# A change to a kernel

A Trainium2 kernel in raw Bass for eight cores. Each change is traced through the code before it is run; then its result is given, and at the end why.

## The inputs

From the reference program:

~~~python
D_MODEL = 1024
BATCH = 1
SEQ = 512
DEPTH = 2
CHUNK = 64
EPS = 1e-6
N_A_LAYERS = DEPTH // 2
N_B_LAYERS = DEPTH - N_A_LAYERS
SSM_EXPAND = 2
D_INNER = SSM_EXPAND * D_MODEL
SSM_HEAD_DIM = 64
N_SSM_HEADS = D_INNER // SSM_HEAD_DIM
N_SSM_GROUPS = 8
HEADS_PER_GROUP = N_SSM_HEADS // N_SSM_GROUPS
D_STATE = 128
SSM_CONV = 4
D_CONV_CH = D_INNER + 2 * N_SSM_GROUPS * D_STATE
D_IN_PROJ = D_INNER + D_CONV_CH + N_SSM_HEADS
ATT_HEAD_DIM = 64
N_Q_HEADS = D_MODEL // ATT_HEAD_DIM
N_KV_HEADS = 4
Q_PER_KV = N_Q_HEADS // N_KV_HEADS
Q_DIM = N_Q_HEADS * ATT_HEAD_DIM
KV_DIM = N_KV_HEADS * ATT_HEAD_DIM
WINDOW = 128
WINDOW_CHUNKS = WINDOW // CHUNK
D_FF = 2816
FFN_CONV = 3
kernel_name = "yoco_mamba2_swa_sink_convffn"
~~~

The reference program's inputs, by name, type and shape, before any split over the cores:

~~~text
x: float32 [1, 512, 1024]
a_norm_pre: float32 [1, 1024]
a_in_proj: float32 [1, 1024, 6176]
a_conv_w: float32 [1, 4, 4096]
a_conv_b: float32 [1, 4096]
a_dt_bias: float32 [1, 32]
a_a_log: float32 [1, 32]
a_d_skip: float32 [1, 32]
a_gate_norm: float32 [1, 2048]
a_out_proj: float32 [1, 2048, 1024]
a_norm_post: float32 [1, 1024]
kv_norm: float32 [1024]
w_kv: float32 [1024, 512]
b_kv: float32 [512]
b_norm_pre: float32 [1, 1024]
w_q: float32 [1, 1024, 1024]
b_q: float32 [1, 1024]
sinks: float32 [1, 16]
w_o: float32 [1, 1024, 1024]
b_o: float32 [1, 1024]
b_norm_post: float32 [1, 1024]
f_norm_pre: float32 [2, 1024]
f_up: float32 [2, 1024, 5632]
f_conv_w: float32 [2, 3, 5632]
f_conv_b: float32 [2, 5632]
f_down: float32 [2, 2816, 1024]
f_norm_post: float32 [2, 1024]
~~~

## The kernel

This version passes the check below. Parts that the changes do not touch are left out, as marked.

~~~python
from contextlib import ExitStack
import numpy as np
import concourse.bass as bass
from concourse import mybir
from concourse.alu_op_type import AluOpType as ALU
F32, F32R = mybir.dt.float32, mybir.dt.float32r
ACT = mybir.ActivationFunctionType
AX_X = mybir.AxisListType.X
EXP_SET = "natural_log_exp_and_others"
P = 128
CORES = 8
DM, SEQ, EPS = 1024, 512, 1e-6
KT = DM // P
DI, NG, NH = 2048, 8, 32
HG = NH // NG
SC = 128
DFF = 2816
# ... lines 18 to 25 stand in the diff
NU = NV + 2
HALO = 4
NC_ = NU + HALO
W0, WC0, V0, Q0T = SEQ - NU, SEQ - NC_, SEQ - NV, SEQ - NQ
L2 = 3 * SC - W0
CS0 = 2 * SC - 1
NCS, CW = SEQ - CS0, W0 - CS0
OUT_K = DI // P
GROUP_SLABS = 6
N_IN = NG * GROUP_SLABS
# ... lines 36 to 46 left out
FIRST_BANKS = (2, 0, 1, 7, 4, 5)
# ... lines 48 to 53 left out
PLACES, _order = [], list(range(RING))
for _n in range(N_SLABS):
# ... lines 56 to 59 left out
    PLACES.append((_place, _held[-1] if _held else None, len(_held) + 1))
    _order.append(_place)
_cols, _n = {}, 0
for _name, _count in (("a_pre", KT), ("a_conv", 4 * 32), ("a_convb", 32), ("a_gate", OUT_K), ("a_post", KT),
                      ("kvn", KT), ("b_kv", 4), ("b_pre", KT), ("b_q", KT), ("b_o", KT), ("b_post", KT),
                      ("f_pre", 2 * KT), ("f_conv", 2 * 3 * 2 * FT), ("f_convb", 2 * 2 * FT), ("f_post", 2 * KT)):
# ... lines 66 to 73 stand in the diff
    def done(self, ins):
        ins.then_inc(self.sem, 1)
        self.n += 1
    def wait(self):
        self.eng.wait_ge(self.sem, self.n)
    def link(self, ins):
        self.done(ins)
        self.wait()
def mid(ap, n):
    p, f = ap.shape
    return ap.rearrange("p (o f) -> p o f", o=1).to_broadcast([p, n, f])
def col(k, name, i):
    return k.par[:, COL[name] + i:COL[name] + i + 1]
# ... lines 87 to 94 stand in the diff
            sp.wait_ge(k.slab_used, N_IN)
        sp.dma_start(k.raw[place], k.d_slabs[n * P:(n + 1) * P, :]).then_inc(k.raw_loaded[place], 16)
    def x_tiles(*tiles):
        for c in tiles:
            sp.dma_start(k.h[:, c, :], k.d_x[:, c, :]).then_inc(k.x_loaded[c], 16)
    sp.dma_start(k.wdt[:, :], k.d_wdt).then_inc(k.wdt_loaded, 16)
    sp.dma_start(k.par[:, :], k.d_par).then_inc(k.par_loaded, 16)
# ... lines 102 to 107 left out
    sp.dma_start(k.hpar[:, :], k.d_hpar).then_inc(k.small_loaded, 16)
    sp.dma_start(k.dtmask[:, :], k.d_dtmask).then_inc(k.small_loaded, 16)
    for half in range(2):
        rows = slice(64 * half, 64 * half + 64)
        sp.dma_start(k.dskip[rows, :], k.d_dskip[half:half + 1, :].to_broadcast([64, 16])).then_inc(k.small_loaded, 16)
    for n in range(3, U0):
        slab(n)
    sp.dma_start(k.nsink[:, :], k.d_sinks.to_broadcast([NQ, 16])).then_inc(k.late_loaded, 16)
    sp.dma_start(k.amask[:, :], k.d_amask).then_inc(k.late_loaded, 16)
    sp.dma_start(k.colmask[:, :], k.d_colmask.to_broadcast([P, NQ])).then_inc(k.late_loaded, 16)
    sp.dma_start(k.rows[:, :], k.d_rows.to_broadcast([OUT, DM])).then_inc(k.late_loaded, 16)
    for n in range(U0, N_SLABS):
        slab(n)
    for half in range(2):
        sp.wait_ge(k.final_done, half + 1)
        t = slice(half * 512, (half + 1) * 512)
        sp.dma_start(k.d_out[:, t], k.down[:, half, :]).then_inc(k.stored, 16)
    sp.wait_ge(k.stored, 32)
def pool_program(k, pool):
    pool.memset(k.ones[:, :], 1.0).then_inc(k.ones_set, 1)
# ... lines 128 to 130 left out
    pool.affine_select(out=k.tri[:, :], in_=k.ones[:, :], compare_op=ALU.is_ge, fill=0.0,
                       base=0, pattern=[[1, P]], channel_multiplier=-1).then_inc(k.consts_ready, 1)
    def add_squares(t, width):
        for c in range(1, KT):
            pool.wait_ge(k.bsq_done, 16 * t + KT + c + 1)
            if c > 1:
# ... lines 137 to 167 stand in the diff
    def weights(n, c, w=P):
        return k.raw[PLACES[n][0]][:, c * w:(c + 1) * w]
    def slab(n, bank, block):
        slab_ready(n)
        for c in range(KT):
            last = block(n, c, bank)
        last.then_inc(k.slab_used, 1)
    def first_slabs(jobs, parts_done, base, also=None, skew=0):
        for step in range(KT + skew * (len(jobs) - 1)):
# ... lines 177 to 180 left out
            for j, (n, bank, block) in enumerate(jobs):
# ... lines 182 to 187 left out
                if c == KT - 1:
                    last.then_inc(k.slab_used, 1)
    pe.wait_ge(k.ones_set, 1)
    pe.wait_ge(k.consts_ready, 2)
    def keep_clock(n, bank=7, at=0):
        for _ in range(n):
            last = pe.matmul(ps[:, bank, at:at + P], k.ones[:, :], k.ones[:, :], start=True, stop=True)
        return last
    def ssd_1(g):
        p = g % 2
        pe.wait_ge(k.xbc_done, g * 4 + 2)
        if g == 0:
            pe.wait_ge(k.z_scaled, 2)
            pe.wait_ge(k.xbc_scaled, 4)
# ... lines 202 to 217 left out
        pe.matmul(ps[:, 3, L2:NU], k.bt[p][:, 3 * SC:], k.ct[p][:, L2:NU], start=True, stop=True).then_inc(k.cb_ready, 1)
    def ssd_2(g):
        pe.wait_ge(k.btok_done, g + 1)
        pe.wait_ge(k.xtok_done, g * 4 + 4)
        pe.wait_ge(k.cbm_done, g + 1)
        for c in range(3):
            out = ps[:, 4, c * 256:(c + 1) * 256] if c < 2 else ps[:, 3, 0:256]
# ... lines 225 to 231 stand in the diff
                last = pe.matmul(ps[r, 5 + j, t], k.xdt[:, c, hh * 64:hh * 64 + 64],
                                 k.csb[g % 2][:, hh, CW + t.start:CW + t.stop], start=True, stop=True)
        last.then_inc(k.ydiag_ready, 1)
    def ssd_4(g):
        pe.wait_ge(k.state_done, g + 1)
        for j, bank in enumerate((7, 4)):
            for c, t in enumerate((slice(0, L2), slice(L2, NU))):
                last = pe.matmul(ps[:, bank, t], k.hst[:, c, j * P:(j + 1) * P], k.ct[g % 2][:, t], start=True, stop=True)
        last.then_inc(k.yoff_ready, 1)
    def ssd_5(g):
        pe.wait_ge(k.gsq_added, g + 1)
        pe.matmul(ps[:, 3, 0:NU], k.ones[:, :], k.gsq[0][:, :], start=True, stop=True).then_inc(k.gate_sums_ready, 1)
    def token_columns():
        pe.wait_ge(k.dtw_done, 1)
        for c in range(4):
            for i, src in enumerate((k.dt_, k.ncs, k.dtw)):
                last = pe.transpose(ps[:, 4, c * 96 + i * NH:c * 96 + (i + 1) * NH], src[:, c * SC:(c + 1) * SC], k.ident[0:NH, 0:NH])
        last.then_inc(k.tok_ready, 1)
    def in_proj_group(G):
        g = G - 1
        for j in range(GROUP_SLABS if G < NG else 2):
            n = G * GROUP_SLABS - 2 + j
            if n < GROUP_SLABS:
                slab(n, FIRST_BANKS[n], window)
                continue
            if G == 1 and j < 5:
                pe.wait_ge(k.xbc_scaled, j - 1)
            elif j < 3:
                pe.wait_ge(k.xbc_scaled, G * 4 + j - 2)
            elif j < 5:
                pe.wait_ge(k.z_scaled, G * 2 + j - 4)
            else:
                pe.wait_ge(k.xbc_scaled, G * 4 + 1)
# ... lines 265 to 293 left out
    for G in range(1, NG + 1):
# ... lines 295 to 299 left out
    def slab_rows(n, src, width, start=False, order=range(KT), free={}):
# ... lines 301 to 466 left out
    for ct in range(CT1):
        if ct >= 3:
            pe.wait_ge(k.u1_done, ct - 2)
        for i in range(4):
# ... lines 471 to 476 left out
            last.then_inc(k.slab_used, 1)
            if n == U1 + 1:
                sum_squares(k.h1sq_done, 3)
    def down_pair(p, ct):
        for e in range(2):
            last = pe.matmul(ps[OUT * e:OUT * e + OUT, 4 + ct, :], k.f1[:, 2 * p + e, :], weights(D1 + 2 * p + e, ct, 512),
                             start=(p == 0), stop=(p == FT // 2 - 1))
            if ct:
                last.then_inc(k.slab_used, 1)
# ... lines 486 to 503 left out
        if ct == 0:
            last.then_inc(k.down_ready, 1)
# ... lines 506 to 520 stand in the diff
        return act.activation(out, out, ACT.Exp, scale=-0.5)
    act.preload_act_table_set(EXP_SET)
# ... lines 523 to 529 stand in the diff
        act.activation(k.hs[:, c, 0, :], k.h[:, c, :], ACT.Copy, scale=col(k, "a_pre", c)).then_inc(k.hi_part_done, 1)
        if c >= 2:
# ... lines 532 to 545 stand in the diff
        act.activation(k.dte[:, :], k.dta[:, :], ACT.Exp, scale=-1.0).then_inc(k.dt_exp, 1)
        act.activation(k.aneg[:, :], k.hpar[:, 1:2], ACT.Exp).then_inc(k.dt_exp, 1)
        tap0(0, 1)
        act.wait_ge(k.dt_u, 1)
        own.link(act.activation(k.dtl[:, :], k.dtu[:, :], ACT.Ln))
        act.activation(k.dtr[:, :], k.dtl[:, :], ACT.Exp, scale=-1.0).then_inc(k.dt_exp, 1)
    def decay_sums():
        act.wait_ge(k.cs_done, 1)
        act.dma_start(k.d_cs, k.cs[:, :]).then_inc(k.cs_stored, 16)
        for c in range(4):
            t = slice(c * SC, (c + 1) * SC)
            act.activation(k.dtw[:, t], k.cs[:, t], ACT.Exp, scale=-1.0, bias=k.cs[:, (c + 1) * SC - 1:(c + 1) * SC]).then_inc(k.dt_exp, 1)
    def load_cs(g):
        if g >= 2:
            act.wait_ge(k.ydiag_ready, g - 1)
        rows = k.d_cs[g * HG:(g + 1) * HG, CS0:SEQ].rearrange("(o h) t -> o h t", o=1)
        act.dma_start(k.csb[g % 2][:, :, :], rows.to_broadcast([P, HG, NCS])).then_inc(k.cs_loaded[g % 2], 16)
    def tap0(G, i):
        tile = (G * 2, G * 2 + 1, G + 16, G + 24)[i]
        if G or i >= 2:
            act.wait_ge(k.xbc_done, G * 4 + i - 1)
        act.wait_ge(k.xbc_scaled, G * 4 + i + 1)
        src, dst = (k.xbc[1][:, HALO:NC_], k.cacc[1][:, 0:NU]) if i == 3 else (k.xbc[i % 2][:, :], k.cacc[i % 2][:, :])
        act.activation(dst, src, ACT.Identity, bias=col(k, "a_convb", tile), scale=col(k, "a_conv", 3 * 32 + tile)).then_inc(k.tap0_done, 1)
    def conv_silu(G, i):
# ... lines 571 to 575 left out
        act.activation(dst, k.cacc[1][:, 0:NU] if i == 3 else k.cacc[i % 2][:, :], ACT.Silu).then_inc(k.xbc_done, 1)
    def exps(g):
        act.wait_ge(k.cs_loaded[g % 2], 16 * (g // 2 + 1))
        if g >= 2:
            act.wait_ge(k.y_done, g * 2 - 2)
        for half in range(2):
            r = slice(64 * half, 64 * half + 64)
            src = k.csb[g % 2][r, :, :].rearrange("p (j e) t -> p e j t", e=2)[:, half, :, CW:NCS]
# ... lines 584 to 592 stand in the diff
            act.wait_ge(k.state_ready, g)
        act.activation(k.btok[:, :, :], ps[:, 7, 0:3 * SC].rearrange("p (c n) -> p c n", c=3), ACT.Copy).then_inc(k.btok_done, 1)
    def gate_copy(g):
# ... lines 596 to 598 left out
        act.activation(k.grstd[:, :], ps[:, 3, 0:NU], ACT.Copy).then_inc(k.gate_copied, 1)
    def gate_rstd(g):
        act.wait_ge(k.gate_copied, g + 1)
        rsqrt(k.grstd[:, :], k.grstd[:, :], scale=1.0 / (DI // NG)).then_inc(k.gate_rstd_done, 1)
    def y_squares(g):
        for j in range(2):
            act.wait_ge(k.y_done, g * 2 + j + 1)
            if j == 0 and g:
# ... lines 607 to 619 stand in the diff
            act.wait_ge(k.z_scaled, g * 2 + j + 1)
            act.activation(k.sz[:, j, :], k.sz[:, j, :], ACT.Silu).then_inc(k.z_done, 1)
        act.preload_act_table_set(EXP_SET)
# ... lines 623 to 626 left out
        if G < NG:
            load_cs(g + 1)
        if g == 0:
            b_tokens(0)
            tap0(1, 0)
            exps(0)
# ... lines 633 to 664 stand in the diff
    gate_copy(NG - 1)
    gate_rstd(NG - 1)
    def mix_squares(t, end, width):
        for m in range(KT):
            if m < KT - 1:
                act.wait_ge(k.mix_ready, (KT - 1) * t + m + 1)
            else:
                act.wait_ge(k.slab_used, end)
            act.activation(k.sqs[:, m, 0:width], ps[:, m, 0:width], ACT.Square).then_inc(k.bsq_done, 1)
        act.wait_ge(k.sq_summed, 2 * t + 1)
        rsqrt(k.rpost[:, 0:width], ps[:, 0, 256:256 + width]).then_inc(k.rstd_done, 1)
    def next_parts(t, name, off, dst, h0, width):
        for c in range(KT):
            act.wait_ge(k.h_done, KT * t + c + 1)
            act.activation(dst[:, c, :], k.h[:, c, h0:SEQ], ACT.Copy, scale=col(k, name, off + c)).then_inc(k.part_done, 1)
            act.activation(k.sqs[:, c, 0:width], k.h[:, c, h0:SEQ], ACT.Square).then_inc(k.bsq_done, 1)
        act.wait_ge(k.sq_summed, 2 * t + 2)
        rsqrt(k.rpre[:, 0:width], ps[:, 7, 0:width]).then_inc(k.rstd_done, 1)
    mix_squares(0, U0, NU)
    next_parts(0, "f_pre", 0, k.hs0, W0, NU)
    for p in range(FT):
# ... lines 686 to 689 left out
        for v in range(2):
            tile = p + v * FT
            act.activation(k.cv[q][:, v, :], k.u[q][:, v, 2:NU], ACT.Identity, bias=col(k, "f_convb", tile),
                           scale=col(k, "f_conv", 2 * 2 * FT + tile)).then_inc(k.ftap0_done, 1)
# ... lines 694 to 707 left out
    def exp_scores(u):
        act.wait_ge(k.nmax_done, u + 1)
        for i in range(4):
            act.activation(k.probs[u][:, i, :], k.probs[u][:, i, :], ACT.Exp, bias=k.nmax[u][:, i:i + 1],
                           scale=CH ** -0.5, accum_out=k.psum_[u][:, i:i + 1])
# ... lines 713 to 743 left out
    for ct in range(CT1):
# ... lines 745 to 748 left out
        for i in range(4):
            tile = 2 * ct + i % 2 + (i // 2) * FT
            last = act.activation(k.cv1[q][:, i, :], k.u1[q][:, i, 2:NQ], ACT.Identity,
                                  bias=col(k, "f_convb", 2 * FT + tile), scale=col(k, "f_conv", (3 + 2) * 2 * FT + tile))
# ... lines 753 to 756 left out
    def low_half(half):
        if half == 0:
            act.wait_ge(k.down_ready, 1)
        else:
            act.wait_ge(k.slab_used, N_SLABS)
        act.activation(k.lowd[:, half, :], ps[OUT:2 * OUT, 4 + half, :], ACT.Copy).then_inc(k.lowd_done, 1)
# ... lines 763 to 771 left out
def dve_program(k, dve):
    ps = k.ps
    own = Steps(dve, k.dve_own)
    dve.memset(k.eps[:, :], EPS).then_inc(k.eps_set, 1)
    dve.wait_ge(k.wdt_hi_done, 1)
    dve.tensor_tensor(k.wdt_lo[:, :], k.wdt[:, :], k.wdt_hi[:, :], ALU.subtract).then_inc(k.wdt_lo_done, 1)
    dve.wait_ge(k.par_loaded, 16)
    for c in range(KT):
        dve.wait_ge(k.hi_part_done, c + 1)
        dve.scalar_tensor_tensor(out=k.hs[:, c, 1, :], in0=k.h[:, c, :], scalar=col(k, "a_pre", c), in1=k.hs[:, c, 0, :],
                                 op0=ALU.mult, op1=ALU.subtract).then_inc(k.lo_part_done, 1)
        dve.wait_ge(k.sq_done, c + 1)
        if c == 0:
            dve.tensor_copy(k.acc[:, :], k.sq[0][:, :]).then_inc(k.sq_added, 1)
        else:
            dve.wait_ge(k.sq_added, c)
            dve.tensor_tensor(k.acc[:, :], k.acc[:, :], k.sq[c % 2][:, :], ALU.add).then_inc(k.sq_added, 1)
    dve.wait_ge(k.rstd_done, 1)
    def scale_xbc(G, i):
        dve.wait_ge(k.slab_used, G * GROUP_SLABS + i + 1)
        if G or i >= 2:
            dve.wait_ge(k.conv_done, G * 4 + i - 1)
            dve.wait_ge(k.tap0_done, G * 4 + i - 1)
        bank = (2, 0, 1, 2)[i] if G else FIRST_BANKS[i]
# ... lines 796 to 804 stand in the diff
        tile = (G * 2, G * 2 + 1, G + 16, G + 24)[i]
        acc, u = k.cacc[i % 2], k.xbc[i % 2]
        dve.wait_ge(k.xbc_scaled, G * 4 + i + 1)
        dve.wait_ge(k.tap0_done, G * 4 + i + 1)
        for s in (1, 2, 3):
            src, dst = (u[:, HALO - s:NC_ - s], acc[:, 0:NU]) if i == 3 else (u[:, 0:SEQ - s], acc[:, s:SEQ])
            ins = dve.scalar_tensor_tensor(out=dst, in0=src, scalar=col(k, "a_conv", (3 - s) * 32 + tile), in1=dst,
                                           op0=ALU.mult, op1=ALU.add)
            if s < 3:
                own.link(ins)
            else:
                ins.then_inc(k.conv_done, 1)
    def scale_z(g, j):
# ... lines 818 to 828 stand in the diff
        conv(0, 0)
        scale_xbc(0, 1)
        dve.wait_ge(k.dt_exp, 1)
        dve.tensor_scalar(k.dtu[:, :], k.dte[:, :], 1.0, None, ALU.add).then_inc(k.dt_u, 1)
        dve.wait_ge(k.dt_u, 1)
        own.link(dve.tensor_scalar(k.dta[:, :], k.dtu[:, :], -1.0, None, ALU.add))
        own.link(dve.tensor_tensor(k.dte[:, :], k.dte[:, :], k.dta[:, :], ALU.subtract))
    def decay_steps():
        dve.wait_ge(k.dt_exp, 3)
        own.link(dve.tensor_tensor(k.dte[:, :], k.dte[:, :], k.dtr[:, :], ALU.mult))
        own.link(dve.tensor_tensor(k.dte[:, :], k.dte[:, :], k.dtl[:, :], ALU.add))
        own.link(dve.scalar_tensor_tensor(out=k.dt_[:, :], in0=k.dtx[:, :], scalar=0.0, in1=k.dte[:, :], op0=ALU.max, op1=ALU.add))
        own.link(dve.tensor_tensor(k.dt_[:, :], k.dt_[:, :], k.dtmask[:, :], ALU.mult))
        own.link(dve.tensor_scalar(k.dta[:, :], k.dt_[:, :], k.aneg[:, :], -1.0, ALU.mult, ALU.mult))
        for c in range(4):
            t = slice(c * SC, (c + 1) * SC)
            own.done(dve.tensor_tensor_scan(out=k.cs[:, t], data0=k.ones[0:NH, :], data1=k.dta[:, t], initial=0.0,
                                            op0=ALU.mult, op1=ALU.add))
        own.wait()
        dve.tensor_scalar(k.ncs[:, :], k.cs[:, :], -1.0, None, ALU.mult).then_inc(k.cs_done, 1)
    def dt_columns():
        dve.wait_ge(k.dt_exp, 7)
        dve.wait_ge(k.cs_done, 1)
        dve.tensor_tensor(k.dtw[:, :], k.dtw[:, :], k.dt_[:, :], ALU.mult).then_inc(k.dtw_done, 1)
    def token_columns():
        dve.wait_ge(k.tok_ready, 1)
# ... lines 855 to 872 stand in the diff
        if g:
            dve.wait_ge(k.ydiag_ready, g)
        for j in range(2):
            dve.wait_ge(k.xtok_ready, g * 2 + j + 1)
            for dst, i, c0, n in ((k.xdt, 0, 2, 2), (k.xdd, 2, 0, 3)):
                h0 = g * HG + 2 * j
                w = tokv[:, c0:c0 + n, i, h0:h0 + 2].rearrange("p c (h o) -> p c h o", o=1)
                dve.tensor_tensor(dst[:, :, j * P:(j + 1) * P].rearrange("p c (h d) -> p c h d", h=2),
                                  ps[:, 5 + j, c0 * SC:(c0 + n) * SC].rearrange("p (c h d) -> p c h d", c=n, h=2),
# ... lines 882 to 890 stand in the diff
        if g:
            dve.wait_ge(k.yoff_ready, g)
        for c in (1, 2):
            w = k.dec[g % 2][:, :, c - 1:c].to_broadcast([P, HG, 64])
            before = ps[:, 4, 0:256] if c == 1 else k.hst[:, 0, :]
            own.link(dve.tensor_tensor(k.htmp[:, :].rearrange("p (h d) -> p h d", h=HG),
                                       before.rearrange("p (h d) -> p h d", h=HG), w, ALU.mult))
            added = ps[:, 4, 256:512] if c == 1 else ps[:, 3, 0:256]
            ins = dve.tensor_tensor(k.hst[:, c - 1, :], k.htmp[:, :], added, ALU.add)
# ... lines 900 to 903 left out
    def ssd_4(g):
        dve.wait_ge(k.ydiag_ready, g + 1)
        for j in range(2):
# ... lines 907 to 915 left out
            dve.tensor_tensor(k.yg[:, tile % 4, :], k.yt[j][:, :], k.sz[:, j, :], ALU.mult).then_inc(k.y_done, 1)
    def add_gate_squares(g):
        dve.wait_ge(k.gsq_done, g * 2 + 2)
        dve.tensor_tensor(k.gsq[0][:, :], k.gsq[0][:, :], k.gsq[1][:, :], ALU.add).then_inc(k.gsq_added, 1)
    def norm_y(g):
        dve.wait_ge(k.gate_rstd_done, g + 1)
# ... lines 922 to 932 stand in the diff
            dt_columns()
            scale_xbc(1, 0)
            token_columns()
        x_tokens(g)
        ssd_1(g)
# ... lines 938 to 946 stand in the diff
                scale_xbc(G, 0)
                conv(G, 0)
        ssd_3(g)
# ... lines 950 to 955 stand in the diff
            conv(G, 1)
            scale_xbc(G, 2)
            if g:
                add_gate_squares(g)
# ... lines 960 to 965 stand in the diff
    conv(0, 1)
    scale_xbc(0, 2)
# ... lines 968 to 970 left out
    for G in range(1, NG + 1):
# ... lines 972 to 974 left out
    def boundary(t, w_post, off, h0, width):
# ... lines 976 to 982 left out
        for c in range(KT):
            own.wait()
            dve.tensor_tensor(k.h[:, c, h0:SEQ], k.h[:, c, h0:SEQ], k.mix[:, c, 0:width], ALU.add).then_inc(k.h_done, 1)
# ... lines 986 to 989 left out
    def f_product(p):
# ... lines 991 to 993 left out
        dve.tensor_tensor(k.f0[:, p, :], k.cv[q][:, 0, :], k.cv[q][:, 1, :], ALU.mult).then_inc(k.f_prod_done, 1)
    for p in range(FT):
        q, b = p % 2, 2 * (p % 3)
        dve.wait_ge(k.slab_used, U0 + 2 * p + 2)
        dve.tensor_tensor(k.u[q][:, :, :], ps[:, b:b + 2, 0:NU], mid(k.rpre[:, 0:NU], 2), ALU.mult).then_inc(k.u_done, 1)
# ... lines 999 to 1001 left out
        for s in (1, 2):
            for v in range(2):
# ... lines 1004 to 1008 left out
                ins = dve.scalar_tensor_tensor(out=k.cv[q][:, v, :], in0=k.u[q][:, v, 2 - s:NU - s], scalar=w, in1=k.cv[q][:, v, :],
# ... lines 1010 to 1038 left out
        for i, bank in enumerate(SCORE_BANKS[u]):
# ... lines 1040 to 1045 left out
        own.link(dve.scalar_tensor_tensor(out=k.nmax[u][:, :], in0=k.rmax[u][:, :], scalar=-(CH ** -0.5), in1=sink, op0=ALU.mult, op1=ALU.min))
# ... lines 1047 to 1106 left out
    for ct in range(CT1):
# ... lines 1108 to 1115 left out
        for s in (1, 2):
            if s == 2:
                own.wait()
            for i in range(4):
                tile = 2 * ct + i % 2 + (i // 2) * FT
                ins = dve.scalar_tensor_tensor(out=k.cv1[q][:, i, :], in0=k.u1[q][:, i, 2 - s:NQ - s],
# ... lines 1122 to 1127 left out
    for half in range(2):
        dve.wait_ge(k.lowd_done, half + 1)
        dve.tensor_tensor(k.down[:, half, :], ps[0:OUT, 4 + half, :], k.lowd[:, half, :], ALU.add).then_inc(k.down_done, 1)
# ... lines 1131 to 1133 left out
    dve.tensor_tensor(k.ss[:, 2:3], k.ss[:, 0:1], k.ss[:, 1:2], ALU.add).then_inc(k.ss_added, 1)
    dve.wait_ge(k.residual_ready, 1)
    dve.wait_ge(k.rcol_done, 3)
    own.wait()
    for half in range(2):
        dve.scalar_tensor_tensor(out=k.down[:, half, :], in0=k.outw[:, half, :], scalar=k.rcol[:, 0:1], in1=ps[0:OUT, 6 + half, :],
                                 op0=ALU.mult, op1=ALU.add).then_inc(k.final_done, 1)
def trunk(nc, d_x, d_slabs, d_wdt, d_par, d_hpar, d_dskip, d_sinks, d_rows, d_dtmask, d_amask, d_colmask, d_out):
# ... lines 1142 to 1146 left out
    with ExitStack() as ctx:
        def sb(stack, name, shape, dt=F32):
            return stack.enter_context(nc.sbuf_tensor(name, shape, dt))
        def two(stack, name, shape, dt=F32):
            return [sb(stack, f"{name}{i}", shape, dt) for i in range(2)]
        k.h = sb(ctx, "h", [P, KT, SEQ])
        k.raw = [sb(ctx, f"raw{s}", [P, DM])[:, :] for s in range(RING)]
        k.par = sb(ctx, "par", [P, N_COLS])
        k.ones, k.ident, k.tri = (sb(ctx, x, [P, P]) for x in ("ones", "ident", "tri"))
        k.eps = sb(ctx, "eps", [P, 1])
        k.rpre = sb(ctx, "rpre", [P, SEQ])
        k.sq = two(ctx, "sq", [P, SEQ])
# ... lines 1159 to 1170 stand in the diff
                k.xdt, k.xdd = sb(s2, "xdt", [P, 2, 256]), sb(s2, "xdd", [P, 3, 256])
                k.cbm = sb(s2, "cbm", [P, NU])
                k.hst, k.htmp = sb(s2, "hst", [P, 2, 256]), sb(s2, "htmp", [P, 256])
                k.dec = two(s2, "dec", [P, HG, 2])
                k.tok = sb(s2, "tok", [P, 4 * 96])
                k.yt, k.yo = two(s2, "yt", [P, NU]), k.htmp[:, 0:NU]
                k.yg, k.grstd = sb(s2, "yg", [P, 4, NU]), sb(s2, "grstd", [P, NU])
                k.gsq = [k.sq[j][:, 0:NU] for j in range(2)]
                k.hpar, k.aneg = sb(s2, "hpar", [NH, 2]), sb(s2, "aneg", [NH, 1])
                k.dskip = sb(s2, "dskip", [P, OUT_K])
                with ExitStack() as s3:
                    k.wdt = sb(s3, "wdt", [P, KT * NH])
                    k.wdt_hi, k.wdt_lo = (sb(s3, x, [P, KT * NH], F32R) for x in ("wdt_hi", "wdt_lo"))
                    k.acc = sb(s3, "acc", [P, SEQ])
                    k.dtx, k.dta, k.dte, k.dtu, k.dt_, k.ncs, k.cs, k.dtmask = (
                        sb(s3, x, [NH, SEQ]) for x in ("dtx", "dta", "dte", "dtu", "dt_", "ncs", "cs", "dtmask"))
                    k.dtr, k.dtl, k.dtw = k.ncs, k.acc[0:NH, :], k.dtu
                with ExitStack() as s3:
                    k.yn = sb(s3, "yn", [P, OUT_K, NU])
            k.rows = sb(st, "rows", [OUT, DM])
            k.nsink, k.amask, k.colmask = sb(st, "nsink", [NQ, 16]), sb(st, "amask", [NQ, NV]), sb(st, "colmask", [P, NQ])
            k.rpost = sb(st, "rpost", [P, NU])
            k.raw += [sb(st, f"more{i}", [P, DM])[:, :] for i in range(MORE)]
            k.sqs, k.mix = sb(st, "sqs", [P, KT, NU]), sb(st, "mix", [P, KT, NU])
# ... lines 1195 to 1219 left out
        k.ps = ctx.enter_context(nc.psum_tensor("ps", [P, 8, 512], F32))
        def sems(*names):
# ... lines 1222 to 1229 stand in the diff
            "wdt_hi_done", "wdt_lo_done", "dt_ready", "dt_scaled", "dt_exp", "dt_u", "cs_done")
        k.dtw_done, k.tok_ready, k.tok_done, k.cs_stored = sems(
# ... lines 1232 to 1239 stand in the diff
            "yoff_ready", "y_done")
        k.gsq_done, k.gsq_added, k.gate_copied, k.gate_sums_ready, k.gate_rstd_done, k.yn_done = sems(
            "gsq_done", "gsq_added", "gate_copied", "gate_sums_ready", "gate_rstd_done", "yn_done")
        k.mix_ready, k.bsq_done, k.bsq_added, k.sq_summed, k.h_done, k.part_done, k.warmed = sems(
            "mix_ready", "bsq_done", "bsq_added", "sq_summed", "h_done", "part_done", "warmed")
        k.u_done, k.ftap0_done, k.fconv_done, k.fsilu_done, k.f_prod_done = sems(
            "u_done", "ftap0_done", "fconv_done", "fsilu_done", "f_prod_done")
        k.hq_done, k.kv_scaled, k.kv_done, k.vtok_ready, k.vtok_done, k.qz_zeroed, k.qz_done = sems(
            "hq_done", "kv_scaled", "kv_done", "vtok_ready", "vtok_done", "qz_zeroed", "qz_done")
        k.scores_ready, k.masked, k.nmax_done, k.exp_done, k.probs_done, k.pt_ready, k.pta_done = sems(
            "scores_ready", "masked", "nmax_done", "exp_done", "probs_done", "pt_ready", "pta_done")
        k.o_ready, k.o_done, k.half_ready, k.mixt_done, k.osq_done, k.sq1_summed, k.rcol_done = sems(
            "o_ready", "o_done", "half_ready", "mixt_done", "osq_done", "sq1_summed", "rcol_done")
        k.h1_done, k.hs1_done, k.h1sq_done, k.u1_done, k.f1tap0_done, k.conv1_done, k.f1silu_done, k.f1_prod_done = sems(
            "h1_done", "hs1_done", "h1sq_done", "u1_done", "f1tap0_done", "conv1_done", "f1silu_done", "f1_prod_done")
        k.down_ready, k.lowd_done, k.down_done, k.residual_ready, k.ss_done, k.ss_added, k.final_done = sems(
            "down_ready", "lowd_done", "down_done", "residual_ready", "ss_done", "ss_added", "final_done")
        k.raw_loaded = [ctx.enter_context(nc.semaphore(f"raw_loaded{s}")) for s in range(RING + MORE)]
        k.ptb_done = [ctx.enter_context(nc.semaphore(f"ptb_done{i}")) for i in range(2)]
        k.cs_loaded = [ctx.enter_context(nc.semaphore(f"cs_loaded{i}")) for i in range(2)]
        k.x_loaded = [ctx.enter_context(nc.semaphore(f"x_loaded{c}")) for c in range(KT)]
        block = ctx.enter_context(nc.Block())
        @block.sync
        def _(sp):
            sp_program(k, sp)
        @block.gpsimd
        def _(pool):
            pool_program(k, pool)
        @block.tensor
        def _(pe):
            pe_program(k, pe)
        @block.scalar
        def _(act):
            act_program(k, act)
        @block.vector
        def _(dve):
            dve_program(k, dve)
def kernel(**inputs):
# ... lines 1278 to 1286 left out
    xbc = DI // P
# ... lines 1288 to 1317 left out
    for core in range(CORES):
        first = (core + 1) * OUT - SEQ
# ... lines 1320 to 1323 left out
        own = {
            "x": padded[core * OUT:core * OUT + SEQ].T.reshape(KT, P, SEQ).transpose(1, 0, 2),
            "dtmask": np.broadcast_to(within.astype(np.float32), (NH, SEQ)),
            "amask": np.where(seen, np.float32(0), np.float32(-1e30)),
            "colmask": within[Q0T:].astype(np.float32)[None],
        }
        own = {n: np.ascontiguousarray(v) for n, v in own.items()} | arrays
# ... lines 1331 to 1338 left out
~~~

## The check

Each version is built for the chip and then run in the instruction-level simulator with its race detector on. The run must end, and the outputs must be finite and agree with the reference within bounds. A version can fail by a data race, a semaphore race, a deadlock, NaN or inf, wrong values, a read of memory that it has not written, or a refusal by the build. The simulator fills memory that was never written with NaN and refuses most reads of bytes that still belong to an earlier tile. The race detector takes semaphore waits and drains, with what follows from them, as order. Queue order serves between TensorE's matmuls and transposes, except in the row-tile case below; on another engine it does not order a compute instruction's write after an earlier compute instruction's read, whatever the distance. It also counts as data races, when nothing orders them, two engines on one PSUM bank and 32-partition quadrant, reads included; two matmuls from different row tiles of one tiling mode into one bank and quadrant; and two Pool instructions in which different Q7 cores both read or both write the same 16 partitions, the cores being counted from each operand's start partition. A wait on an engine's compute instruction covers its earlier compute instructions. Most reads of SBUF or PSUM bytes last written under another tensor's name are refused, padding included.

## Change 1, to the kernel above

~~~diff
--- before.py
+++ after.py
@@ -18,8 +18,10 @@
 FT = DFF // P
 CH = 64
 RING = 6
-MORE = 18
+MORE = 16
+HALVES = 5
 EARLY = 4
+POOL_LOWS = 6
 OUT = CH
 NQ = OUT + 2
 NV = 3 * CH
@@ -66,8 +68,12 @@
     _cols[_name] = _n
     _n += _count
 COL, N_COLS = _cols, _n
+def split_order(n):
+    return n // GROUP_SLABS * 3 + n % GROUP_SLABS if n < N_IN and n % GROUP_SLABS < 3 else None
 class Core:
-    pass
+    def lo_ready(self, n):
+        i = split_order(n)
+        return (self.lo_pool, i + 1) if i < POOL_LOWS else (self.lo_dve, i - POOL_LOWS + 1)
 class Steps:
     def __init__(self, eng, sem):
         self.eng, self.sem, self.n = eng, sem, 0
@@ -87,8 +93,8 @@
 def sp_program(k, sp):
     def slab(n):
         place, before, _ = PLACES[n]
-        if before is not None and before < N_IN:
-            sp.wait_ge(k.lo_pool, before + 1)
+        if before is not None and split_order(before) is not None:
+            sp.wait_ge(*k.lo_ready(before))
         elif before is not None:
             sp.wait_ge(k.slab_used, before + 1)
         elif n == MORE0:
@@ -137,31 +143,41 @@
                 pool.wait_ge(k.bsq_added, t * (KT - 1) + c - 1)
             before = k.stream_sums[:, 0:width] if c > 1 else k.sqs[:, 0, 0:width]
             pool.tensor_tensor(k.stream_sums[:, 0:width], before, k.sqs[:, c, 0:width], ALU.add).then_inc(k.bsq_added, 1)
-    for n in range(N_IN):
-        s = n % RING
-        pool.wait_ge(k.hi_act, n + 1)
-        pool.tensor_tensor(k.wlo[s][:, :], k.raw[PLACES[n][0]], k.whi[s][:, :], ALU.subtract).then_inc(k.lo_pool, 1)
+    def window_part(c):
+        pool.wait_ge(k.x_loaded[c], 16)
+        pool.tensor_scalar(k.hw[:, c, :], k.h[:, c, WC0:SEQ], col(k, "a_pre", c), None, ALU.mult).then_inc(k.window_done, 1)
+    splits = [n for n in range(N_IN) if split_order(n) is not None]
+    for n in splits[:3]:
+        low_slab(k, pool, n)
+    pool.wait_ge(k.par_loaded, 16)
+    for c in range(KT):
+        window_part(c)
+    for n in splits[3:POOL_LOWS]:
+        low_slab(k, pool, n)
     add_squares(0, NU)
     add_squares(1, NV)
+def low_slab(k, eng, n):
+    i = split_order(n)
+    eng.wait_ge(k.hi_act, i + 1)
+    eng.tensor_tensor(k.wlo[i % HALVES][:, :], k.raw[PLACES[n][0]], k.whi[i % HALVES][:, :], ALU.subtract).then_inc(k.lo_ready(n)[0], 1)
 def pe_program(k, pe):
     ps = k.ps
     def parts(n, c, w=P):
-        s = n % RING
+        s = split_order(n) % HALVES
         return k.whi[s][:, c * w:(c + 1) * w], k.wlo[s][:, c * w:(c + 1) * w]
     def full(n, c, bank):
         wh, wl = parts(n, c)
         pe.matmul(ps[:, bank, :], wh, k.hs[:, c, 0, :], start=(c == 0), stop=False)
         pe.matmul(ps[:, bank, :], wh, k.hs[:, c, 1, :], start=False, stop=False)
         return pe.matmul(ps[:, bank, :], wl, k.hs[:, c, 0, :], start=False, stop=(c == KT - 1))
-    def split(n, c, bank, src, width, start, stop):
-        wh, wl = parts(n, c)
-        pe.matmul(ps[:, bank, 0:2 * width], wh, src, start=start, stop=False)
-        return pe.matmul(ps[:, bank, 0:width], wl, src[:, 0, :], start=False, stop=stop)
     def window(n, c, bank):
-        return split(n, c, bank, k.hs[:, c, :, WC0:SEQ], NC_, c == 0, c == KT - 1)
+        if n < GROUP_SLABS and n % GROUP_SLABS == 3:
+            pe.wait_ge(k.window_done, c + 1)
+        src = k.hw[:, c, :] if n % GROUP_SLABS == 3 else k.hw[:, c, HALO:]
+        return pe.matmul(ps[:, bank, 0:src.shape[1]], weights(n, c), src, start=(c == 0), stop=(c == KT - 1))
     def slab_ready(n):
-        if n < N_IN:
-            pe.wait_ge(k.lo_pool, n + 1)
+        if split_order(n) is not None:
+            pe.wait_ge(*k.lo_ready(n))
         else:
             place, _, held = PLACES[n]
             pe.wait_ge(k.raw_loaded[place], 16 * held)
@@ -225,7 +241,7 @@
             last = pe.matmul(out, k.btok[:, c, :], k.xdd[:, c, :], start=True, stop=True)
         last.then_inc(k.state_ready, 1)
     def ssd_3(g):
-        pe.wait_ge(k.m_done, g * 4 + 4)
+        pe.wait_ge(k.m_done, g * 2 + 2)
         for hh in range(HG):
             j, r = hh // 2, slice(64 * (hh % 2), 64 * (hh % 2) + 64)
             for c, t in enumerate((slice(0, L2), slice(L2, NU))):
@@ -506,15 +522,13 @@
 def act_program(k, act):
     ps = k.ps
     own = Steps(act, k.act_own)
-    made = [0]
-    def his(end):
-        for n in range(made[0], min(end, N_IN)):
-            if n >= RING:
-                act.wait_ge(k.slab_used, n - RING + 1)
-            place, _, held = PLACES[n]
-            act.wait_ge(k.raw_loaded[place], 16 * held)
-            act.activation(k.whi[n % RING][:, :], k.raw[place], ACT.Copy).then_inc(k.hi_act, 1)
-        made[0] = max(made[0], end)
+    def high(G, j):
+        n, i = G * GROUP_SLABS + j, 3 * G + j
+        if i >= HALVES:
+            act.wait_ge(k.slab_used, (i - HALVES) // 3 * GROUP_SLABS + (i - HALVES) % 3 + 1)
+        place, _, held = PLACES[n]
+        act.wait_ge(k.raw_loaded[place], 16 * held)
+        act.activation(k.whi[i % HALVES][:, :], k.raw[place], ACT.Copy).then_inc(k.hi_act, 1)
     def rsqrt(out, src, scale=1.0 / DM):
         n = src.shape[0]
         own.link(act.activation(out, src, ACT.Ln, bias=k.eps[0:n, :], scale=scale))
@@ -523,7 +537,7 @@
     act.wait_ge(k.eps_set, 1)
     act.wait_ge(k.wdt_loaded, 16)
     act.activation(k.wdt_hi[:, :], k.wdt[:, :], ACT.Copy).then_inc(k.wdt_hi_done, 1)
-    his(1)
+    high(0, 0)
     act.wait_ge(k.par_loaded, 16)
     for c in range(KT):
         act.wait_ge(k.x_loaded[c], 16)
@@ -532,14 +546,13 @@
             act.wait_ge(k.sq_added, c - 1)
         act.activation(k.sq[c % 2][:, :], k.h[:, c, :], ACT.Square).then_inc(k.sq_done, 1)
         if c in (1, 3):
-            his((c + 1) // 2 + 1)
-    his(RING)
+            high(0, (c + 1) // 2)
     act.wait_ge(k.small_loaded, 16 * 4)
     act.wait_ge(k.sums_ready, 1)
     rsqrt(k.rpre[:, :], ps[:, 6, :]).then_inc(k.rstd_done, 1)
     def softplus_steps():
         tap0(0, 0)
-        his(RING + 1)
+        high(1, 0)
         act.wait_ge(k.dt_scaled, 1)
         own.link(act.activation(k.dtx[:, :], k.dta[:, :], ACT.Identity, bias=k.hpar[:, 0:1]))
         own.link(act.activation(k.dta[:, :], k.dtx[:, :], ACT.Abs))
@@ -584,9 +597,14 @@
             act.activation(k.e2[g % 2][r, :, :], src, ACT.Exp).then_inc(k.e_done, 1)
         act.activation(k.dec[g % 2][:, :, :], k.csb[g % 2][:, :, 0:SC + 1:SC], ACT.Exp).then_inc(k.e_done, 1)
     def decays(g):
+        if g == 0:
+            act.wait_ge(k.tok_done, 1)
+        act.wait_ge(k.e_done, g * 3 + 3)
         for hh in range(HG):
-            act.wait_ge(k.seg_done, g * HG + hh + 1)
-            act.activation(k.csb[g % 2][:, hh, CW:NCS], k.csb[g % 2][:, hh, CW:NCS], ACT.Exp).then_inc(k.l_done, 1)
+            h = g * HG + hh
+            for c, t in ((2, slice(CW, CW + L2)), (3, slice(CW + L2, NCS))):
+                last = act.activation(k.csb[g % 2][:, hh, t], k.csb[g % 2][:, hh, t], ACT.Exp, bias=k.tok[:, c * 96 + NH + h:c * 96 + NH + h + 1])
+            last.then_inc(k.l_done, 1)
     def b_tokens(g):
         act.wait_ge(k.btok_ready, g + 1)
         if g:
@@ -607,13 +625,13 @@
                 act.wait_ge(k.gate_sums_ready, g)
             act.activation(k.gsq[j][:, :], k.yg[:, (g * 2 + j) % 4, :], ACT.Square).then_inc(k.gsq_done, 1)
     def in_group(G):
-        g, first = G - 1, G * GROUP_SLABS - 2 + RING
-        his(first + 1)
+        g = G - 1
+        if G + 1 < NG:
+            high(G + 1, 0)
         if g:
             gate_copy(g - 1)
         conv_silu(g, 2)
         conv_silu(g, 3)
-        his(first + 2)
         if g:
             b_tokens(g)
         for j in range(2):
@@ -633,32 +651,31 @@
         else:
             gate_rstd(g - 1)
         decays(g)
-        if G < NG:
-            if g == 0:
-                tap0(1, 1)
-            his(first + 3)
-            exps(g + 1)
-            if g:
-                tap0(G, 0)
         if G == NG:
             return
+        if g == 0:
+            tap0(1, 1)
+        exps(g + 1)
+        if g:
+            tap0(G, 0)
+        if G + 1 < NG:
+            high(G + 1, 1)
         conv_silu(G, 0)
-        his(first + 4)
         if g:
             tap0(G, 1)
         y_squares(g)
         conv_silu(G, 1)
         tap0(G, 2)
-        his(first + 5)
-        his(first + 6)
+        if G + 1 < NG:
+            high(G + 1, 2)
         tap0(G, 3)
     softplus_steps()
     conv_silu(0, 0)
     tap0(0, 2)
     conv_silu(0, 1)
-    his(RING + 2)
+    high(1, 1)
     tap0(0, 3)
-    his(RING + 4)
+    high(1, 2)
     for G in range(1, NG + 1):
         in_group(G)
     y_squares(NG - 1)
@@ -796,9 +813,7 @@
         if i == 3:
             if G:
                 dve.wait_ge(k.z_scaled, G * 2)
-            own.link(dve.tensor_tensor(k.wtmp[:, :, :], ps[:, bank, 0:2 * NC_].rearrange("p (a t) -> p a t", a=2),
-                                       mid(k.rpre[:, WC0:SEQ], 2), ALU.mult))
-            dve.tensor_tensor(k.xbc[1][:, 0:NC_], k.wtmp[:, 0, :], k.wtmp[:, 1, :], ALU.add).then_inc(k.xbc_scaled, 1)
+            dve.tensor_tensor(k.xbc[1][:, 0:NC_], ps[:, bank, 0:NC_], k.rpre[:, WC0:SEQ], ALU.mult).then_inc(k.xbc_scaled, 1)
         else:
             dve.tensor_tensor(k.xbc[i % 2][:, :], ps[:, bank, :], k.rpre[:, :], ALU.mult).then_inc(k.xbc_scaled, 1)
     def conv(G, i):
@@ -818,11 +833,8 @@
         dve.wait_ge(k.slab_used, g * GROUP_SLABS + GROUP_SLABS - 1 + j)
         if g:
             dve.wait_ge(k.y_done, g * 2)
-        dve.wait_ge(*((k.z_scaled, g * 2 + 1) if j else (k.xbc_scaled, g * 4 + 4)))
         bank = j if g else FIRST_BANKS[4 + j]
-        own.link(dve.tensor_tensor(k.wtmp[:, :, :], ps[:, bank, 0:2 * NC_].rearrange("p (a t) -> p a t", a=2),
-                                   mid(k.rpre[:, WC0:SEQ], 2), ALU.mult))
-        dve.tensor_tensor(k.sz[:, j, :], k.wtmp[:, 0, HALO:], k.wtmp[:, 1, HALO:], ALU.add).then_inc(k.z_scaled, 1)
+        dve.tensor_tensor(k.sz[:, j, :], ps[:, bank, 0:NU], k.rpre[:, W0:SEQ], ALU.mult).then_inc(k.z_scaled, 1)
     def dt_steps():
         dve.wait_ge(k.dt_ready, 1)
         dve.tensor_tensor(k.dta[:, :], ps[0:NH, 3, :], k.rpre[0:NH, :], ALU.mult).then_inc(k.dt_scaled, 1)
@@ -855,18 +867,10 @@
         dve.tensor_copy(k.tok[:, :], ps[:, 4, 0:4 * 96]).then_inc(k.tok_done, 1)
         dve.wait_ge(k.tok_done, 1)
     tokv = k.tok[:, :].rearrange("p (c i h) -> p c i h", c=4, i=3)
-    def segments(g):
-        dve.wait_ge(k.cs_loaded[g % 2], 16 * (g // 2 + 1))
-        dve.wait_ge(k.e_done, g * 3 + 3)
-        for hh in range(HG):
-            for c, t in ((2, slice(CW, CW + L2)), (3, slice(CW + L2, NCS))):
-                h = g * HG + hh
-                last = dve.tensor_scalar(k.csb[g % 2][:, hh, t], k.csb[g % 2][:, hh, t], tokv[:, c, 1, h:h + 1], 0.0, ALU.add, ALU.min)
-            last.then_inc(k.seg_done, 1)
     def ssd_1(g):
         dve.wait_ge(k.cb_ready, g + 1)
         if g:
-            dve.wait_ge(k.m_done, g * 4)
+            dve.wait_ge(k.m_done, g * 2)
         dve.tensor_tensor(k.cbm[:, 0:L2], ps[:, 3, 0:L2], k.tri[:, SC - L2:SC], ALU.mult)
         dve.tensor_tensor(k.cbm[:, L2:NU], ps[:, 3, L2:NU], k.tri[:, :], ALU.mult).then_inc(k.cbm_done, 1)
     def x_tokens(g):
@@ -882,9 +886,10 @@
                                   w.to_broadcast([P, n, 2, 64]), ALU.mult).then_inc(k.xtok_done, 1)
     def ssd_2(g):
         dve.wait_ge(k.cbm_done, g + 1)
-        for hh in range(HG):
-            dve.wait_ge(k.l_done, g * 4 + hh + 1)
-            dve.tensor_tensor(k.csb[g % 2][:, hh, CW:NCS], k.csb[g % 2][:, hh, CW:NCS], k.cbm[:, :], ALU.mult).then_inc(k.m_done, 1)
+        for j in range(2):
+            dve.wait_ge(k.l_done, g * HG + 2 * j + 2)
+            m = k.csb[g % 2][:, 2 * j:2 * j + 2, CW:NCS]
+            dve.scalar_tensor_tensor(out=m, in0=m, scalar=1.0, in1=mid(k.cbm[:, :], 2), op0=ALU.min, op1=ALU.mult).then_inc(k.m_done, 1)
     def ssd_3(g):
         dve.wait_ge(k.state_ready, g + 1)
         dve.wait_ge(k.e_done, g * 3 + 3)
@@ -922,11 +927,12 @@
         for tile in (2 * g, 2 * g + 1):
             dve.scalar_tensor_tensor(out=k.yn[:, tile, :], in0=k.yg[:, tile % 4, :], scalar=col(k, "a_gate", tile),
                                      in1=k.grstd[:, :], op0=ALU.mult, op1=ALU.mult).then_inc(k.yn_done, 1)
+    def low(G, j):
+        if G < NG:
+            low_slab(k, dve, G * GROUP_SLABS + j)
     def in_group(G):
         g = G - 1
         scale_z(g, 0)
-        if g:
-            segments(g)
         scale_z(g, 1)
         if g == 0:
             decay_steps()
@@ -938,9 +944,9 @@
         if g == 0:
             scale_xbc(1, 1)
             conv(1, 0)
-            segments(g)
         else:
             norm_y(g - 1)
+        low(G + 1, 0)
         ssd_2(g)
         if G < NG:
             if g:
@@ -950,6 +956,7 @@
         if g and G < NG:
             scale_xbc(G, 1)
         ssd_4(g)
+        low(G + 1, 1)
         if G < NG:
             if g == 0:
                 add_gate_squares(0)
@@ -960,6 +967,7 @@
             conv(G, 2)
             scale_xbc(G, 3)
             conv(G, 3)
+            low(G + 1, 2)
     dve.wait_ge(k.small_loaded, 16 * 4)
     scale_xbc(0, 0)
     dt_steps()
@@ -1159,12 +1167,12 @@
         k.stream_sums = k.sq[0]
         with ExitStack() as st:
             with ExitStack() as s2:
-                k.whi = [sb(s2, f"whi{s}", [P, DM], F32R) for s in range(RING)]
-                k.wlo = [sb(s2, f"wlo{s}", [P, DM], F32R) for s in range(RING)]
+                k.whi = [sb(s2, f"whi{s}", [P, DM], F32R) for s in range(HALVES)]
+                k.wlo = [sb(s2, f"wlo{s}", [P, DM], F32R) for s in range(HALVES)]
                 k.hs = sb(s2, "hs", [P, KT, 2, SEQ], F32R)
                 k.xt, k.bt, k.ct = two(s2, "xt", [P, 2, SEQ]), two(s2, "bt", [P, SEQ]), two(s2, "ct", [P, NU])
                 k.cacc, k.xbc = two(s2, "cacc", [P, SEQ]), two(s2, "xbc", [P, SEQ])
-                k.wtmp = sb(s2, "wtmp", [P, 2, NC_])
+                k.hw = sb(s2, "hw", [P, KT, NC_])
                 k.sz, k.e2 = sb(s2, "sz", [P, 2, NU]), two(s2, "e2", [P, 2, NU])
                 k.csb = two(s2, "csb", [P, HG, NCS])
                 k.btok = sb(s2, "btok", [P, 3, P])
@@ -1222,8 +1230,8 @@
             return [ctx.enter_context(nc.semaphore(name)) for name in names]
         k.wdt_loaded, k.par_loaded, k.small_loaded, k.late_loaded, k.stored, k.ones_set, k.consts_ready, k.eps_set = sems(
             "wdt_loaded", "par_loaded", "small_loaded", "late_loaded", "stored", "ones_set", "consts_ready", "eps_set")
-        k.hi_act, k.lo_pool, k.slab_used, k.act_own, k.dve_own = sems(
-            "hi_act", "lo_pool", "slab_used", "act_own", "dve_own")
+        k.hi_act, k.lo_pool, k.lo_dve, k.window_done, k.slab_used, k.act_own, k.dve_own = sems(
+            "hi_act", "lo_pool", "lo_dve", "window_done", "slab_used", "act_own", "dve_own")
         k.hi_part_done, k.lo_part_done, k.sq_done, k.sq_added, k.sums_ready, k.rstd_done = sems(
             "hi_part_done", "lo_part_done", "sq_done", "sq_added", "sums_ready", "rstd_done")
         k.wdt_hi_done, k.wdt_lo_done, k.dt_ready, k.dt_scaled, k.dt_exp, k.dt_u, k.cs_done = sems(
@@ -1232,8 +1240,8 @@
             "dtw_done", "tok_ready", "tok_done", "cs_stored")
         k.xbc_scaled, k.tap0_done, k.conv_done, k.xbc_done, k.z_scaled, k.z_done, k.e_done = sems(
             "xbc_scaled", "tap0_done", "conv_done", "xbc_done", "z_scaled", "z_done", "e_done")
-        k.seg_done, k.l_done, k.cb_ready, k.cbm_done, k.m_done = sems(
-            "seg_done", "l_done", "cb_ready", "cbm_done", "m_done")
+        k.l_done, k.cb_ready, k.cbm_done, k.m_done = sems(
+            "l_done", "cb_ready", "cbm_done", "m_done")
         k.btok_ready, k.btok_done, k.xtok_ready, k.xtok_done, k.state_ready, k.state_done, k.ydiag_ready = sems(
             "btok_ready", "btok_done", "xtok_ready", "xtok_done", "state_ready", "state_done", "ydiag_ready")
         k.yoff_ready, k.y_done = sems(
~~~

### Trace

1. Hunks in order.
- Constants: MORE 18→16, HALVES=5, POOL_LOWS=6.
- `split_order` and `lo_ready` added. The SP waits for raw places change.
- Pool: six low halves and `hw`. `low_slab` is shared with DVE.
- PE: `parts` index i%5. `window` becomes one plain fp32 matmul from `raw` and `hw`. `slab_ready` and the m_done count change.
- ACT: `his`→`high`. `decays` adds `bias=k.tok` and replaces DVE `segments`.
- DVE: single-op scaling for C and z, `ssd_2` in two instructions, `low` added three times per group.
- SBUF: whi/wlo 5 each, wtmp→hw. Semaphores: seg_done removed, lo_dve and window_done added.

2. Indices. `split_order` gives n=0,1,2→0,1,2; 6,7,8→3,4,5; 12→6; 44→23. Pool makes i=0..5, so lo_pool ends at 6. DVE makes `low(2,0)` (i=6, lo_dve 1) up to `low(7,2)` (i=23, lo_dve 18), since `if G < NG` stops group 8. ACT makes groups 0 and 1 before `in_group`, then 2..7 under `G + 1 < NG`. Each hi_act number i+1 matches its order.

3. Can a half be overwritten while PE reads it? `high(1,2)`: i=5, waits slab_used 1, reuses whi[0] of slab 0. `high(2,0)`: i=6, waits 2, slab 1. `high(7,2)`: i=23, i-5=18, waits 37, slab 36, which is split 18. wlo has no wait of its own, but `eng.wait_ge(k.hi_act, i + 1)` follows ACT's slab_used wait, so both halves are free, also where DVE's i=6 replaces Pool's i=1.

4. Raw places. Those six-place rounds keep slab types aligned. Slab 6 waits lo_pool 1 (and lo came after hi), slab 9 waits slab_used 4, because slab 3 is now read by PE directly. Slab 18 waits lo_dve 1 for slab 12; slab 48, if it follows 42, waits 16 of 18. PE's `window` now takes `raw_loaded` at 16*held through the else branch. The next DMA into that place needs slab_used, so the semaphore cannot run ahead.

5. Is there a cycle? `high(2,0)` stands at the start of ACT's group 1 and needs slab 12. SP has slabs 9, 10, 11 in front, needing slab_used 4, 5, 6, and slab 12 needs lo_pool 4. Slabs 4 and 5 are reached by `slab(n, FIRST_BANKS[n], window)` with no ACT wait in that branch. lo_pool 4 needs `high(1,0)`, earlier in `softplus_steps`, and Pool's windows, which need only x and par. Middle trip G=4: `high(5,0)`, n=30, needs slab_used 24, the z1 slab 23; PE waits xbc_scaled 15 there, made in DVE's group 3. `high(5,1)` needs lo of 25, made by DVE in group 3. `high(5,2)`: i=17, slab_used 25, slab 24; it follows `tap0(4,2)`, which already waited for slab 26's scaling. Last trip G=8 calls no high or low.

6. DVE side of the same question. `low(G+1,0)` needs only ACT's first item. `low(G+1,1)` needs what precedes `high(G+1,1)`: `decays(g)`, `exps(g+1)` waiting y_done 2g, `tap0(G,0)` waiting xbc_scaled 4G+1. All are made by DVE earlier: y_done 2g is from group g-1, scale_xbc(G,0) precedes `ssd_4`. For g=0 `tap0(1,1)` wants xbc_scaled 6, made before `ssd_2(0)`. `low(G+1,2)` comes after conv(G,3), which needs `tap0(G,3)`; ACT issues `high(G+1,2)` before that. No cycle appears in the printed lines; PE's interleaving is partly left out.

7. `hw`. NQ=66, NU=194, NC_=198, WC0=314, W0=318. Pool writes all 198 columns of each c. Slab 3 waits window_done c+1 through 8, and slabs 4, 5 and later follow on PE. C reads 198 columns, z reads `HALO:`, 194 columns starting at 318. DVE multiplies PSUM 0:198 by rpre[314:] and 0:194 by rpre[318:]. Widths and scaling by a_pre agree. The operands are both F32 in SBUF; Pool's operands are SBUF with a [P,1] scalar, and x_loaded and par_loaded are waited.

8. Removed wtmp links. Did they order anything else? xbc[1] for i=3 waits conv_done and tap0_done 4G+2. sz waits y_done 2g. wtmp itself is gone. Rewrites of yg and htmp across groups on DVE still have conv's and ssd_3's `own.link` between them, which cover earlier instructions.

9. `decays`. tokv[:, c, 1, h] is tok column c*96+32+h, the same as the bias slice. ACT waits tok_done once. Its in-place write starts at CW=63 and covers column 128, which `dec` reads; `k.e_done, g * 3 + 3` closes that and the two e2 reads. The cs_loaded wait sits in `exps(g)`, earlier on ACT. tok_done for g=0 needs dtw and decay_sums, not decays.

10. Clamp. Before: exp(min(d,0))·cbm. Now: min(exp(d),1)·cbm. These are equal for all d. For masked s>t the difference is positive, up to 128 steps, so exp may overflow to inf. min(inf,1)=1, times 0 from tri gives 0, so no NaN arises. The inf would be an intermediate in csb only; the inputs' size is not printed. This is the numeric risk.

11. `ssd_2`: j=0 waits l_done 4g+2, j=1 waits 4g+4. in0 and out are the same [P,2,194], and `mid(k.cbm, 2)` has this shape. m_done grows by 2 per group; PE waits 2g+2, ssd_1 waits 2g before rewriting cbm. Both users changed.

12. Space and aliasing. s2 loses 8192 for four halves, gains 6336-1584=4752. MORE loses 8192. In st, rows 4096 plus small tiles of about 1.9 KiB plus 65536 ends near 71.5 KB, below the 73728 of whi+wlo+hs. So the extra slabs still cover only buffers PE has finished at slab_used N_IN. sqs and mix now fall across hs, xt and bt; sqs is written after mix_ready, which follows PE's use of yn.

13. Does 22 places suffice? The down pass increments slab_used only `if ct:`, so if ct=0 runs over all pairs first, FT=22 slabs stay resident. RING+MORE=22 holds exactly that if the rotation is cyclic; lines 56 to 59 and 486 to 503 are left out.

14. Weighing. No printed line breaks an order or count. Remaining risks: an overflow inf being flagged, and the exact 22-place fit. The riskiest new access is DVE's write of `wlo[i % HALVES]`, closed by `eng.wait_ge(k.hi_act, i + 1)` behind ACT's slab_used wait. The forecast is a pass.

Verdict before the run: it passes the check (chance of passing: 82 in 100).

### Result

The version produced NaN or inf.

~~~text
NonfiniteError: dt.float32@csb0_set+643:[[1028, 128], [1, 128]]_acted has 1264 nonfinite elements, 7.71484375%
~~~

## Trying a fix

Step 10 names this fault. Offset 643 in `csb0` is `2*257+129`: `hh=2`, column `CW+L2`, the 128 columns of chunk 3. 1264 of 128*128 elements overflow in the new `ACT.Exp` with `bias=k.tok[...]`, and the `min` of `ssd_2` comes later. The exponent must be clamped first, on ACT.

~~~diff
--- before.py
+++ after.py
@@ -261,5 +261,5 @@
         pe.wait_ge(k.dtw_done, 1)
         for c in range(4):
-            for i, src in enumerate((k.dt_, k.ncs, k.dtw)):
+            for i, src in enumerate((k.dt_, k.cs, k.dtw)):
                 last = pe.transpose(ps[:, 4, c * 96 + i * NH:c * 96 + (i + 1) * NH], src[:, c * SC:(c + 1) * SC], k.ident[0:NH, 0:NH])
         last.then_inc(k.tok_ready, 1)
@@ -604,6 +604,8 @@
             h = g * HG + hh
             for c, t in ((2, slice(CW, CW + L2)), (3, slice(CW + L2, NCS))):
-                last = act.activation(k.csb[g % 2][:, hh, t], k.csb[g % 2][:, hh, t], ACT.Exp, bias=k.tok[:, c * 96 + NH + h:c * 96 + NH + h + 1])
-            last.then_inc(k.l_done, 1)
+                last = act.activation(k.csb[g % 2][:, hh, t], k.csb[g % 2][:, hh, t], ACT.Relu, scale=-1.0, bias=k.tok[:, c * 96 + NH + h:c * 96 + NH + h + 1])
+        own.link(last)
+        for hh in range(HG):
+            act.activation(k.csb[g % 2][:, hh, CW:NCS], k.csb[g % 2][:, hh, CW:NCS], ACT.Exp, scale=-1.0).then_inc(k.l_done, 1)
     def b_tokens(g):
         act.wait_ge(k.btok_ready, g + 1)
~~~

`Relu` of cs_s - cs_t is -min(d, 0), so `Exp` with `scale=-1.0` never exceeds 1, in both chunks. `tok` must now hold `k.cs`, which is finished before `dtw_done`; the removed `segments` was the only printed user of the negated column. `own.link` orders the in-place rewrite, and `l_done` still grows by four per group. No space is added. A left-out reader of that column or the 22-place fit could still fail; a pass is likelier. Chance of passing: 83 in 100.

The patched version passed the check.

The run confirms that clamping before the exponential cures the fault; nothing was run on a chip. The patch adds a `Relu` pass on ACT, and `own.link(last)` holds the first `Exp` until all heads are clamped. The `ALU.min` in `ssd_2` is now idle and could go. The forecast's "the only printed user of the negated column" is false of the failing version, where `decays` read it as its bias.

## Why change 1 failed

The rule that decides: the check stops at a nonfinite value in an activation's own output, although a later instruction would bound it. The rule comes from the message, which names a tile in SBUF.

Before the change, the `0.0, ALU.add, ALU.min` of `segments` held the exponent at or below 0. By the code, the masked product still came out 0, so likely only the check objects.

The trace in hindsight. Step 10 went wrong in its closing. It found the exact place and said "exp may overflow to inf", then closed on the final product: "so no NaN arises. The inf would be an intermediate in csb only". The check asks in one sentence that the outputs be finite, but its list of failures names "NaN or inf" without limiting it to the outputs. Step 14 then ranked the inf as a leftover risk.

The removed clamp showed what kept the exponential in range. With 127 steps, a mean `dta` size of about 0.70 per step is enough to overflow; the input values are not printed, but nothing printed bounded them.

Smaller slips: step 10's "up to 128 steps" is 127. Step 12's "four halves" is two tiles, one `whi` and one `wlo`, which together give the 8192 bytes. The patched version passed with the 22 places that step 14 feared left as they were.

To carry over. When a clamp moves from before an exponential to after it, bound the exponential's argument over the masked elements too, because this check inspects an activation's own output and not only the masked product.
